# A change to a kernel

A Trainium2 kernel in Tile. Each change is traced through the code before it is run; then its result is given, and at the end why.

## The inputs

From the reference program:

~~~python
D_MODEL = 1024
BATCH = 1
SEQ = 2048
DEPTH = 1
CHUNK = 64
N_PREV_CHUNKS = 8
BAND = N_PREV_CHUNKS + 1
D_MIX = D_MODEL
HEAD_DIM = 64
ATTN_WIDTH = D_MIX // 2
N_ATTN_HEADS = ATTN_WIDTH // HEAD_DIM
CONV_WIDTH = D_MIX // 4
CONV_K = 3
POOL_WIDTH = D_MIX - ATTN_WIDTH - CONV_WIDTH
POOL_WINDOWS = (2, 4, 8, 16)
N_POOL_GROUPS = len(POOL_WINDOWS)
POOL_GROUP = POOL_WIDTH // N_POOL_GROUPS
REL_CLIP = 128
D_IN = 3 * ATTN_WIDTH + 3 * CONV_WIDTH + POOL_WIDTH
D_FF = 4 * D_MODEL
EPS = 1e-6
NEG_INF = -1e30
kernel_name = "hybrid_chunked_attn_conv_pool_trunk"
_drawn_inputs = setup_inputs
def setup_inputs(seed: int = 0) -> dict:
    key = jax.random.key(seed)
    ks = jax.random.split(key, 13)
    f32 = jnp.float32
    L = DEPTH
    x = jax.random.normal(ks[0], (BATCH, SEQ, D_MODEL), f32)
    norm1_g = 1.0 + 0.05 * jax.random.normal(ks[1], (L, D_MODEL), f32)
    w_in = jax.random.normal(ks[2], (L, D_MODEL, D_IN), f32) * D_MODEL ** -0.5
    q_norm_g = 1.0 + 0.05 * jax.random.normal(ks[3], (L, HEAD_DIM), f32)
    k_norm_g = 1.0 + 0.05 * jax.random.normal(ks[4], (L, HEAD_DIM), f32)
    rel_bias = 0.1 * jax.random.normal(ks[5], (L, N_ATTN_HEADS, 2 * REL_CLIP + 1), f32)
    conv_w = jax.random.normal(ks[6], (L, CONV_K, CONV_WIDTH), f32) * CONV_K ** -0.5
    pool_w = jax.random.normal(ks[7], (L, N_POOL_GROUPS, POOL_GROUP, POOL_GROUP), f32) * POOL_GROUP ** -0.5
    pool_scale = 0.5 + 0.1 * jax.random.normal(ks[8], (L, POOL_WIDTH), f32)
    w_out = jax.random.normal(ks[9], (L, D_MIX, D_MODEL), f32) * D_MIX ** -0.5
    norm2_g = 1.0 + 0.05 * jax.random.normal(ks[10], (L, D_MODEL), f32)
    w_mlp1 = jax.random.normal(ks[11], (L, D_MODEL, D_FF), f32) * D_MODEL ** -0.5
    w_mlp2 = jax.random.normal(ks[12], (L, D_FF, D_MODEL), f32) * D_FF ** -0.5
    return {"x": x, "norm1_g": norm1_g, "w_in": w_in, "q_norm_g": q_norm_g,
            "k_norm_g": k_norm_g, "rel_bias": rel_bias, "conv_w": conv_w,
            "pool_w": pool_w, "pool_scale": pool_scale, "w_out": w_out,
            "norm2_g": norm2_g, "w_mlp1": w_mlp1, "w_mlp2": w_mlp2}
def setup_inputs(seed=0):
    import zlib
    import numpy as np
    out = dict(_drawn_inputs(seed))
    spreads = {}
    factors = {'q_norm_g': 8.0, 'k_norm_g': 8.0, 'rel_bias': 8.0}
    for name, (base, spread) in spreads.items():
        noise = np.random.default_rng([zlib.crc32(name.encode()), seed]).standard_normal(out[name].shape)
        drawn = base * np.exp(spread * noise) if base else spread * noise
        out[name] = __import__('jax').numpy.asarray(drawn.astype(out[name].dtype))
    for name, factor in factors.items():
        out[name] = (out[name] * factor).astype(out[name].dtype)
    return out
~~~

## The kernel

This version passes the check below.

~~~python
from contextlib import ExitStack
import concourse.bass as bass
import concourse.tile as tile
from concourse import mybir
from concourse.masks import make_identity
from concourse._compat import with_exitstack
F32 = mybir.dt.float32
F32R = mybir.dt.float32r
F16 = mybir.dt.float16
BF16 = mybir.dt.bfloat16
AF = mybir.ActivationFunctionType
ALU = mybir.AluOpType
AX = mybir.AxisListType
PSUM = bass.MemoryType.PSUM
DRAM = bass.MemoryType.DRAM
P = 128
D = 1024
S = 2048
H = 8
HD = 64
FF = 4096
EPS = 1e-6
NEG = -1e30
TB = 512
NB = S // TB
NT = TB // P
KT = D // P
TM = 1024
PSC = 16384.0
WOPS, RAWS, TMPS = 12, 7, 7
C_G1, C_G2, C_QG, C_KG, C_CW, C_PS, C_FB = 0, 8, 16, 17, 18, 24, 26
NCOL = 34
AHEAD = 1500
WIN = (2, 4, 8, 16)
def weave(tc, main, side):
    n = 0
    while True:
        with tc.high_priority(offset=AHEAD):
            if next(main, StopIteration) is StopIteration:
                break
        for _ in range(3 if n == 0 else n % 2):
            next(side, None)
        n += 1
    for _ in side:
        pass
@with_exitstack
def trunk(ctx, tc, xT, cols, cinv, w_qkv, w_cp, w_out, w1, w2, nbias, pool_w, outT):
    nc = tc.nc
    sc, ve, te, gp, sy = nc.scalar, nc.vector, nc.tensor, nc.gpsimd, nc.sync
    const = ctx.enter_context(tc.tile_pool(name="const", bufs=1))
    dram = ctx.enter_context(tc.tile_pool(name="dram", bufs=1, space=DRAM))
    sm = ctx.enter_context(tc.tile_pool(name="sm", bufs=2))
    low, high = ExitStack(), ExitStack()
    psd = low.enter_context(tc.tile_pool(name="psd", bufs=2, space=PSUM))
    psa = high.enter_context(tc.tile_pool(name="psa", bufs=1, space=PSUM, side="right"))
    wraw = low.enter_context(tc.tile_pool(name="wraw", bufs=3))
    wsp = low.enter_context(tc.tile_pool(name="wsp", bufs=5))
    po = low.enter_context(tc.tile_pool(name="po", bufs=1))
    p1 = high.enter_context(tc.tile_pool(name="p1", bufs=1, side="right"))
    scr = high.enter_context(tc.tile_pool(name="scr", bufs=3, side="right"))
    hd = high.enter_context(tc.tile_pool(name="hd", bufs=2, side="right"))
    def pd(name, tag="d"):
        if tag == "d":
            return psd.tile([P, 512], F32, tag="d", name=name)
        return psa.tile([P, 512], F32, tag=tag, bufs=2, name=name)
    def pbig(name, tag):
        return psa.tile([P, 2, 512], F32, tag=tag, bufs=1, name=name)
    ident = const.tile([P, P], F32, name="ident")
    make_identity(nc, ident)
    col = const.tile([P, NCOL], F32, name="col")
    sy.dma_start(col, cols)
    cin = const.tile([P, 2, 16], F32, name="cin")
    sy.dma_start(cin, cinv)
    ones = const.tile([P, 1], F32, name="ones")
    ve.memset(ones, 1.0)
    ones16 = const.tile([P, 1], BF16, name="ones16")
    ve.memset(ones16, 1.0)
    qgs = const.tile([P, 1], F32, name="qgs")
    ve.scalar_tensor_tensor(out=qgs, in0=col[:, C_QG : C_QG + 1], scalar=0.125, in1=col[:, C_KG : C_KG + 1], op0=ALU.mult, op1=ALU.mult)
    x2d = dram.tile([KT, P, S], F32, name="x2d")
    r2d = dram.tile([NB, P, TB], F32, name="r2d")
    bd = dram.tile([H, P, 640], F32, name="bd")
    kd = dram.tile([H, P, S], F32, name="kd")
    vd = dram.tile([2, H, P, NT * 3 * HD], BF16, name="vd")
    def load_w(src, name, shape):
        raw = wraw.tile([P, 512], F32, tag="raw", name="r" + name)
        sy.dma_start(raw, src)
        w = wsp.tile([P, 2, 512], F32R, tag="w", name=name)
        sc.copy(w[:, 0], raw)
        ve.tensor_tensor(out=w[:, 1], in0=raw, in1=w[:, 0].bitcast(F32), op=ALU.subtract)
        return w.rearrange("p s (a b) -> p s a b", a=shape)
    def mm3(out, ah, al, bh, bl, start, stop):
        te.matmul(out, ah, bh, start=start, stop=False)
        te.matmul(out, ah, bl, start=False, stop=False)
        te.matmul(out, al, bh, start=False, stop=stop)
    def rsqrt(pool, a, n, tag):
        s = pool.tile([P, n], F32, tag=tag + "s", name=tag + "s")
        sc.activation(s, a, AF.Sqrt)
        r = pool.tile([P, n], F32, tag=tag + "r", name=tag + "r")
        ve.reciprocal(r, s)
        t = pool.tile([P, n], F32, tag=tag + "t", name=tag + "t")
        ve.tensor_tensor(out=t, in0=r, in1=r, op=ALU.mult)
        ve.tensor_tensor(out=t, in0=t, in1=a, op=ALU.mult)
        ve.tensor_scalar(t, t, -0.5, 1.5, op0=ALU.mult, op1=ALU.add)
        ve.tensor_tensor(out=r, in0=r, in1=t, op=ALU.mult)
        return r
    def scratch(name):
        return scr.tile([P, 512], F32, tag="s", name=name)
    pw = p1.tile([P, 2, 2, P], F32R, name="pw")
    pwr = scratch("pwr")
    sy.dma_start(pwr[:, :256], pool_w)
    pwv = pwr[:, :256].rearrange("p (j n) -> p j n", j=2)
    sc.copy(pw[:, 0], pwv)
    ve.tensor_tensor(out=pw[:, 1], in0=pwv, in1=pw[:, 0].bitcast(F32), op=ALU.subtract)
    z = p1.tile([P, 2, 2 + TB], F32, name="z")
    uh = p1.tile([P, 2, 16 + TB], F32, name="uh")
    ve.memset(z[:, :, 0:2], 0.0)
    ve.memset(uh[:, :, 0:16], 0.0)
    def bias_tables():
        for h in range(H):
            t = hd.tile([P, 640], F32, tag="bias", bufs=2, name=f"bi{h}")
            ve.memset(t[:, :384], 0.0)
            ve.memset(t[64:128, 0:64], NEG)
            nb = scratch(f"nb{h}")
            sy.dma_start(nb[:, :256], nbias[h])
            ve.tensor_scalar(t[:, 384:640], nb[:, :256], col[:, C_FB + h : C_FB + h + 1], None, op0=ALU.subtract)
            ve.memset(t[0:64, 576:640], NEG)
            sy.dma_start(bd[h], t)
    def sumsq(acc, src, first, pool):
        if first:
            sc.activation(acc, src, AF.Square)
        else:
            q = pool.tile([P, TB + 16], F32, tag="win", bufs=2, name="sq")[:, :TB] if pool is scr else pool.tile([P, 512], F32, tag="sq", bufs=1, name="sq")
            sc.activation(q, src, AF.Square)
            gp.tensor_tensor(out=acc, in0=acc, in1=q, op=ALU.add)
    def token_cols(acc, name):
        t = pd(name)
        for i in range(NT):
            te.matmul(t[:, i : i + 1], acc[:, i * P : (i + 1) * P], ones, start=True, stop=True)
        c = sm.tile([P, NT], F32, tag="ms", name=name + "c")
        ve.tensor_scalar(c, t[:, :NT], 1.0 / D, EPS, op0=ALU.mult, op1=ALU.add)
        return c
    def row_bcast(cs, name):
        t = pd(name)
        for i in range(NT):
            te.matmul(t[:, i * P : (i + 1) * P], cs[:, i : i + 1].broadcast_to([P, P]), ident, start=True, stop=True)
        return t
    cn = const.tile([P, FF // P], F32, name="cn")
    sq2 = const.tile([P, 64], F32, name="sq2")
    def survey():
        def norms(ft, sqs):
            t = pd(f"cn{ft}")
            for half in range(2):
                for kk in range(4):
                    te.matmul(t[:, 0:1], sqs[half][:, kk], ones16, start=half + kk == 0, stop=half == 1 and kk == 3)
            ve.tensor_copy(cn[:, ft : ft + 1], t[:, 0:1])
        last = None
        for ft in range(FF // P):
            sqs = []
            for half in range(2):
                raw = scr.tile([P, 512], F32, tag="x", bufs=3, name=f"pr{ft}_{half}")
                sy.dma_start(raw, w1[ft, half])
                q = scr.tile([P, 4, P], BF16, tag="pq", bufs=4, name=f"pq{ft}_{half}")
                sc.activation(q.rearrange("p a b -> p (a b)"), raw, AF.Square)
                sqs.append(q)
            if last:
                norms(*last)
            last = (ft, sqs)
            yield
        norms(*last)
        for i in range(64):
            raw = scr.tile([P, 512], F32, tag="x", bufs=3, name=f"ps{i}")
            sy.dma_start(raw, w2[i // 16, (i // 2) % 8, i % 2])
            q = scr.tile([P, 512], BF16, tag="pq", bufs=4, name=f"pt{i}")
            sc.activation(q, raw, AF.Square, accum_out=sq2[:, i : i + 1])
            if i % 2:
                yield
    surveyed = survey()
    g2s = const.tile([P, KT], F32, name="g2s")
    sw = const.tile([P, 2], F32, name="sw")
    beta = const.tile([P, 1], F32, name="beta")
    def scales():
        for _ in surveyed:
            pass
        m = const.tile([P, 4], F32, name="m")
        gg = const.tile([P, KT], F32, name="gg")
        ve.tensor_reduce(out=m[:, 0:1], in_=cn, axis=AX.X, op=ALU.max)
        ve.tensor_tensor(out=gg, in0=col[:, C_G2 : C_G2 + KT], in1=col[:, C_G2 : C_G2 + KT], op=ALU.mult)
        ve.tensor_reduce(out=m[:, 1:2], in_=gg, axis=AX.X, op=ALU.max)
        ve.tensor_reduce(out=m[:, 2:3], in_=sq2, axis=AX.X, op=ALU.max)
        for i in range(3):
            t = pd(f"mx{i}")
            te.matmul(t[:, :P], m[:, i : i + 1].broadcast_to([P, P]), ident, start=True, stop=True)
            ve.tensor_reduce(out=m[:, i : i + 1], in_=t[:, :P], axis=AX.X, op=ALU.max)
        ve.tensor_scalar(m[:, 0:3], m[:, 0:3], 1.05, 1e-30, op0=ALU.mult, op1=ALU.max)
        p = const.tile([P, 3], F32, name="p")
        sc.activation(p, m[:, 0:3], AF.Sqrt)
        big = const.tile([P, 3], F32, name="big")
        ve.tensor_scalar(big, p, 16777216.0, None, op0=ALU.mult)
        ve.tensor_tensor(out=p, in0=big, in1=p, op=ALU.add)
        ve.tensor_tensor(out=p, in0=p, in1=big, op=ALU.subtract)
        ve.reciprocal(big, p)
        ve.tensor_scalar(sw[:, 0:1], big[:, 0:1], 8192.0, None, op0=ALU.mult)
        ve.tensor_scalar(sw[:, 1:2], big[:, 2:3], 8192.0, None, op0=ALU.mult)
        ve.tensor_scalar(g2s, col[:, C_G2 : C_G2 + KT], big[:, 1:2], 256.0, op0=ALU.mult, op1=ALU.mult)
        ve.tensor_tensor(out=m[:, 3:4], in0=p[:, 0:1], in1=p[:, 1:2], op=ALU.mult)
        ve.tensor_tensor(out=m[:, 3:4], in0=m[:, 3:4], in1=m[:, 3:4], op=ALU.mult)
        ve.tensor_scalar(m[:, 3:4], m[:, 3:4], 2.0**-17, None, op0=ALU.mult)
        ve.tensor_tensor(out=beta, in0=m[:, 3:4], in1=p[:, 2:3], op=ALU.mult)
    def block(b, prev_out):
        t0 = b * TB
        xgs = [p1.tile([P, 2, TB], F32R, tag="xg", bufs=KT, name=f"xg{b}_{k}") for k in range(KT)]
        acc = p1.tile([P, TB], F32, tag="acc", name=f"acc{b}")
        def load_x(k):
            xr = scr.tile([P, 512], F32, tag="x", bufs=3, name=f"x{b}_{k}")
            sy.dma_start(xr, xT[k * P : (k + 1) * P, t0 : t0 + TB])
            g = col[:, C_G1 + k : C_G1 + k + 1]
            xg = xgs[k]
            sc.activation(xg[:, 0], xr, AF.Copy, scale=g)
            ve.scalar_tensor_tensor(out=xg[:, 1], in0=xr, scalar=g, in1=xg[:, 0].bitcast(F32), op0=ALU.mult, op1=ALU.subtract)
            sumsq(acc, xr, k == 0, scr)
        nrm = {}
        v = p1.tile([P, H, NT, 3, HD], BF16, tag="v", name=f"v{b}")
        def project(c):
            if c != 1:
                bigs = [pbig(f"a{b}_{c}_{i}", "st"[i]) for i in range(2)]
                ac = [bigs[i // 2][:, i % 2] for i in range(4)]
            else:
                ac = [pd(f"a{b}_{c}_{i}", "ad"[i % 2]) for i in range(4)]
            for k in range(KT):
                if c == 0:
                    load_x(k)
                w = load_w(w_qkv[c, k], f"wq{b}_{c}_{k}", 1)
                for i in range(NT):
                    mm3(ac[i], xgs[k][:, 0, i * P : (i + 1) * P], xgs[k][:, 1, i * P : (i + 1) * P], w[:, 0, 0], w[:, 1, 0], k == 0, k == KT - 1)
            return ac
        acq = project(0)
        ms1 = token_cols(acc, f"ms1_{b}")
        rstd = rsqrt(sm, ms1, NT, "r1")
        epsq = sm.tile([P, NT], F32, tag="epsq", name=f"epsq{b}")
        ve.tensor_scalar(epsq, ms1, EPS, None, op0=ALU.mult)
        def normalize(ac, nm):
            ss = sm.tile([P, NT, H], F32, tag="ss", name=f"ss{nm}{b}")
            for i in range(NT):
                q = scratch(f"sq{nm}{b}_{i}")
                sc.activation(q, ac[i], AF.Square)
                ve.tensor_reduce(out=ss[:, i], in_=q.rearrange("p (h d) -> p h d", h=H), axis=AX.X, op=ALU.add)
                ve.tensor_scalar(ss[:, i], ss[:, i], 1.0 / HD, epsq[:, i : i + 1], op0=ALU.mult, op1=ALU.add)
            f = rsqrt(sm, ss.rearrange("p t h -> p (t h)"), NT * H, "rq")
            o = p1.tile([P, NT, TB], F32, tag="n" + nm, name=f"n{nm}{b}")
            for i in range(NT):
                ve.tensor_tensor(
                    out=o[:, i].rearrange("p (h d) -> p h d", h=H),
                    in0=ac[i].rearrange("p (h d) -> p h d", h=H),
                    in1=f[:, i * H : (i + 1) * H].unsqueeze(2).broadcast_to([P, H, HD]),
                    op=ALU.mult,
                )
            return o
        if b == 0:
            bias_tables()
        ack = project(1)
        nrm["q"] = normalize(acq, "q")
        acv = project(2)
        nrm["k"] = normalize(ack, "k")
        R = p1.tile([P, TB], F32, tag="acc", name=f"R{b}")
        for i in range(NT):
            tv = scratch(f"tv{b}_{i}")
            sc.activation(tv, acv[i], AF.Copy, scale=rstd[:, i : i + 1])
            tvh = tv.rearrange("p (h d) -> p h d", h=H)
            ve.tensor_copy(v[:, :, i, 0], tvh)
            ve.tensor_tensor(out=tvh, in0=tvh, in1=v[:, :, i, 0], op=ALU.subtract)
            ve.tensor_copy(v[:, :, i, 1], tvh)
            ve.tensor_tensor(out=v[:, :, i, 2], in0=tvh, in1=v[:, :, i, 1], op=ALU.subtract)
        if b < NB - 1:
            for h in range(H):
                sy.dma_start(vd[b % 2, h], v[:, h].rearrange("p t s d -> p (t s d)"))
        rb = row_bcast(rstd, f"rb{b}")
        sc.copy(R, rb)
        mix = po.tile([P, 2, KT, TB], F32R, tag="mix", name=f"mix{b}")
        def prep(hp):
            nat = {}
            for nm in "kq":
                tp = pd(f"t{nm}{b}_{hp}", "a")
                for i in range(NT):
                    te.transpose(tp[:, i * P : (i + 1) * P], nrm[nm][:, i, hp * P : (hp + 1) * P], ident)
                hi = hd.tile([P, TB], F32R, tag=nm + "hi", bufs=2 if nm == "q" else 1, name=f"{nm}hi{b}_{hp}")
                lo = hd.tile([P, TB], F32R, tag=nm + "lo", bufs=1, name=f"{nm}lo{b}_{hp}")
                if nm == "k":
                    sc.copy(hi, tp)
                    ve.tensor_tensor(out=lo, in0=tp, in1=hi.bitcast(F32), op=ALU.subtract)
                else:
                    sc.activation(hi, tp, AF.Copy, scale=qgs)
                    ve.scalar_tensor_tensor(out=lo, in0=tp, scalar=qgs, in1=hi.bitcast(F32), op0=ALU.mult, op1=ALU.subtract)
                nat[nm] = (hi, lo)
            res = []
            for j in range(2):
                h = 2 * hp + j
                rows = slice(64 * j, 64 * j + 64)
                orow = slice(64 - 64 * j, 128 - 64 * j)
                for part, r in ((0, rows), (1, orow)):
                    sy.dma_start(kd[h, r, t0 : t0 + TB], nat["k"][part][rows].bitcast(F32))
                kx = hd.tile([P, 2 * TB], F32R, tag="kx", bufs=2, name=f"kx{b}_{h}")
                first = 0 if b else TB
                sy.dma_start(kx[:, first:].bitcast(F32), kd[h, :, t0 - TB + first : t0 + TB])
                qs = hd.tile([P, TB], F32R, tag="qs", bufs=2, name=f"qs{b}_{h}")
                for part, r in ((1, rows), (0, orow)):
                    sy.dma_start(qs[r].bitcast(F32), nat["q"][part][rows].bitcast(F32))
                vp = None
                if b:
                    vp = hd.tile([P, NT, 3, HD], BF16, tag="vp", bufs=2, name=f"vp{b}_{h}")
                    sy.dma_start(vp.rearrange("p t s d -> p (t s d)"), vd[(b - 1) % 2, h])
                bi = hd.tile([P, 640], F32, tag="bias", bufs=2, name=f"b{b}_{h}")
                sy.dma_start(bi, bd[h])
                res.append((kx, qs, nat["q"][0][rows], rows, vp, bi))
            return res
        def scores(u, st):
            hp, j, i = u
            h = 2 * hp + j
            kx, qs, qh, rows, vp, bi = st["heads"][j]
            lo_t = max(0, 4 * b + i - 4) - (4 * b - 4)
            nk = (4 + i + 1 - lo_t) * P
            hk = nk // 2
            c0 = lo_t * P
            s = pbig(f"s{b}_{h}_{i}", "s")
            for e in range(2):
                ks = slice(c0 + e * hk, c0 + (e + 1) * hk)
                te.matmul(s[:, e, :hk], qs[:, i * P : (i + 1) * P], kx[:, ks], start=True, stop=False)
                te.matmul(s[:, e, :hk], qh[:, i * P : (i + 1) * P], kx[rows, ks], start=False, stop=True)
            sb = hd.tile([P, 640], F32, tag="sb", bufs=2, name=f"sb{b}_{h}_{i}")
            nmx = sm.tile([P, 1], F32, tag="nmx", bufs=4, name=f"nm{b}_{h}_{i}")
            ve.tensor_tensor_reduce(
                out=sb[:, :nk].rearrange("p (e k) -> p e k", e=2),
                in0=s[:, :, :hk],
                in1=bi[:, 640 - nk :].rearrange("p (e k) -> p e k", e=2),
                scale=-1.0, scalar=3.0e38, op0=ALU.add, op1=ALU.min, accum_out=nmx,
            )
            sc.activation(sb[:, :nk], sb[:, :nk], AF.Exp, bias=nmx, scale=-1.0, accum_out=st["l"][:, i, j : j + 1])
            return sb, lo_t, nk, vp
        def values(u, st, sb, lo_t, nk, vp):
            hp, j, i = u
            h = 2 * hp + j
            pt = pbig(f"pt{b}_{h}_{i}", "t").rearrange("p a b -> p (a b)")
            nkt = nk // P
            for m in range(nkt):
                te.transpose(pt[:, m * P : (m + 1) * P], sb[:, m * P : (m + 1) * P], ident)
            pp = hd.tile([P, 2, 640], F16, tag="pp", name=f"pp{b}_{h}_{i}")
            sc.activation(pp[:, 0, :nk], pt[:, :nk], AF.Copy, scale=PSC)
            ve.scalar_tensor_tensor(out=pp[:, 1, :nk], in0=pt[:, :nk], scalar=PSC, in1=pp[:, 0, :nk], op0=ALU.mult, op1=ALU.subtract)
            for m in range(nkt):
                a = lo_t + m
                vv = vp[:, a] if a < 4 else v[:, h, a - 4]
                ms_ = slice(m * P, (m + 1) * P)
                for r, (pi, vi) in enumerate(((0, 0), (0, 1), (0, 2), (1, 0), (1, 1))):
                    te.matmul(st["y"][:, i, j], pp[:, pi, ms_], vv[:, vi], start=(m == 0 and r == 0), stop=(m == nkt - 1 and r == 4))
            if j == 1 and i == NT - 1:
                rl = sm.tile([P, NT, 2], F32, tag="rl", name=f"rl{b}_{hp}")
                ve.reciprocal(rl, st["l"])
                ve.tensor_scalar(rl, rl, 1.0 / PSC, None, op0=ALU.mult)
                yn = hd.tile([P, NT, 2, HD], F32, tag="yn", bufs=1, name=f"yn{b}_{hp}")
                ve.tensor_tensor(out=yn, in0=st["y"], in1=rl.unsqueeze(3).broadcast_to([P, NT, 2, HD]), op=ALU.mult)
                yt = pd(f"yt{b}_{hp}", "a")
                for i in range(NT):
                    te.transpose(yt[:, i * P : (i + 1) * P], yn[:, i].rearrange("p h d -> p (h d)"), ident)
                sc.copy(mix[:, 0, hp], yt)
                ve.tensor_tensor(out=mix[:, 1, hp], in0=yt, in1=mix[:, 0, hp].bitcast(F32), op=ALU.subtract)
        def attention():
            ready = prep(0)
            yield
            pending = None
            for hp in range(H // 2):
                st = {"heads": ready}
                st["l"] = sm.tile([P, NT, 2], F32, tag="l", name=f"l{b}_{hp}")
                for j in range(2):
                    if j == 1 and hp < H // 2 - 1:
                        ready = prep(hp + 1)
                        yield
                    for i in range(NT):
                        u = (hp, j, i)
                        got = scores(u, st)
                        if pending:
                            values(*pending)
                        if j == 0 and i == 0:
                            st["y"] = pd(f"y{b}_{hp}", "a").rearrange("p (t h d) -> p t h d", t=NT, h=2)
                        pending = (u, st, *got)
                        yield
            values(*pending)
            yield
        def dense(g):
            t = pd(f"cp{b}_{g}")
            for half in range(2):
                w = load_w(w_cp[g, half], f"wc{b}_{g}_{half}", 4)
                for kk in range(4):
                    k = half * 4 + kk
                    mm3(t, w[:, 0, kk], w[:, 1, kk], xgs[k][:, 0], xgs[k][:, 1], k == 0, k == KT - 1)
            return t
        def split(e, src):
            sc.copy(mix[:, 0, e], src)
            ve.tensor_tensor(out=mix[:, 1, e], in0=src, in1=mix[:, 0, e].bitcast(F32), op=ALU.subtract)
        def convpool():
            def windows(j):
                n = TB + 16
                u = uh[:, j]
                sums = []
                prev, w, lo = u, 1, 0
                levels = 2 * j + 2
                for lev in range(levels):
                    o = scr.tile([P, n], F32, tag="win", bufs=2, name=f"w{b}_{j}_{lev}")
                    lo += w
                    r = slice(64, 128) if lev == levels - 1 else slice(0, 128)
                    gp.tensor_tensor(out=o[r, lo:], in0=prev[r, lo:], in1=prev[r, lo - w : n - w], op=ALU.add)
                    sums.append(o)
                    prev, w = o, 2 * w
                mh = scr.tile([P, 2, TB], F32R, tag="mh", bufs=1, name=f"mh{b}_{j}")
                m = scratch(f"m{b}_{j}")
                for half in range(2):
                    r = slice(64 * half, 64 * half + 64)
                    ws = sums[levels - 2 + half]
                    ve.scalar_tensor_tensor(out=m[r], in0=ws[r, 16:], scalar=1.0 / WIN[2 * j + half], in1=u[r, 16:], op0=ALU.mult, op1=ALU.subtract)
                    if b == 0:
                        ve.tensor_tensor(out=m[r, 0:16], in0=ws[r, 16:32], in1=cin[r, j], op=ALU.mult)
                        ve.tensor_tensor(out=m[r, 0:16], in0=m[r, 0:16], in1=u[r, 16:32], op=ALU.subtract)
                sc.copy(mh[:, 0], m)
                ve.tensor_tensor(out=mh[:, 1], in0=m, in1=mh[:, 0].bitcast(F32), op=ALU.subtract)
                return mh
            def mapped(j, mh):
                t = pd(f"pl{b}_{j}")
                mm3(t, pw[:, 0, j], pw[:, 1, j], mh[:, 0], mh[:, 1], True, True)
                g = col[:, C_PS + j : C_PS + j + 1]
                sc.activation(mix[:, 0, 6 + j], t, AF.Copy, scale=g)
                ve.scalar_tensor_tensor(out=mix[:, 1, 6 + j], in0=t, scalar=g, in1=mix[:, 0, 6 + j].bitcast(F32), op0=ALU.mult, op1=ALU.subtract)
            def conv():
                for j in range(2):
                    t = dense(3 * j)
                    hs = scratch(f"hs{b}_{j}")
                    ve.tensor_tensor(out=hs, in0=t, in1=R, op=ALU.mult)
                    yield
                    t = dense(3 * j + 1)
                    gs = scratch(f"gs{b}_{j}")
                    ve.tensor_tensor(out=gs, in0=t, in1=R, op=ALU.mult)
                    if b:
                        ve.tensor_copy(z[:, j, 0:2], z[:, j, TB : TB + 2])
                    ve.tensor_tensor(out=z[:, j, 2:], in0=hs, in1=gs, op=ALU.mult)
                    yy = scratch(f"yc{b}_{j}")
                    cw = [col[:, C_CW + 2 * i + j : C_CW + 2 * i + j + 1] for i in range(3)]
                    sc.activation(yy, z[:, j, 0:TB], AF.Copy, scale=cw[0])
                    ve.scalar_tensor_tensor(out=yy, in0=z[:, j, 1 : TB + 1], scalar=cw[1], in1=yy, op0=ALU.mult, op1=ALU.add)
                    ve.scalar_tensor_tensor(out=yy, in0=z[:, j, 2 : TB + 2], scalar=cw[2], in1=yy, op0=ALU.mult, op1=ALU.add)
                    yield
                    t = dense(3 * j + 2)
                    gb = scratch(f"gb{b}_{j}")
                    ve.tensor_tensor(out=gb, in0=t, in1=R, op=ALU.mult)
                    ve.tensor_tensor(out=yy, in0=yy, in1=gb, op=ALU.mult)
                    split(4 + j, yy)
                    yield
            for j in range(2):
                t = dense(6 + j)
                if b:
                    ve.tensor_copy(uh[:, j, 0:16], uh[:, j, TB : TB + 16])
                ve.tensor_tensor(out=uh[:, j, 16:], in0=t, in1=R, op=ALU.mult)
                yield
            steps = conv()
            for j in range(2):
                mh = windows(j)
                next(steps)
                yield
                next(steps)
                yield
                mapped(j, mh)
            yield from steps
        acc2 = po.tile([P, TB], F32, tag="acc2", name=f"acc2{b}")
        def outproj():
            for d in range(KT):
                t = pd(f"o{b}_{d}")
                xr = po.tile([P, 512], F32, tag="xo", bufs=2, name=f"xo{b}_{d}")
                sy.dma_start(xr, xT[d * P : (d + 1) * P, t0 : t0 + TB])
                for half in (1, 0):
                    w = load_w(w_out[d, half], f"wo{b}_{d}_{half}", 4)
                    for kk in range(4):
                        k = half * 4 + kk
                        mm3(t, w[:, 0, kk], w[:, 1, kk], mix[:, 0, k], mix[:, 1, k], half == 1 and kk == 0, half == 0 and kk == 3)
                ve.tensor_tensor(out=xr, in0=xr, in1=t, op=ALU.add)
                sy.dma_start(x2d[d, :, t0 : t0 + TB], xr)
                sumsq(acc2, xr, d == 0, po)
                yield
        def stats():
            ms2 = token_cols(acc2, f"ms2_{b}")
            r2 = rsqrt(sm, ms2, NT, "r1")
            rb2 = row_bcast(r2, f"rb2{b}")
            r2s = po.tile([P, 512], F32, tag="sq", bufs=1, name=f"r2s{b}")
            sc.copy(r2s, rb2)
            sy.dma_start(r2d[b], r2s)
        def pace(steps):
            for n, _ in enumerate(steps):
                next(surveyed, None)
                if n % 8 == 0:
                    next(surveyed, None)
                yield
        def side():
            yield from prev_out[0]
            c = convpool()
            for _ in range(2):
                next(c)
                yield
            prev_out[1]()
            yield from c
        weave(tc, attention(), pace(side()))
        return outproj(), stats
    prev_out = (iter(()), lambda: None)
    for b in range(NB):
        prev_out = block(b, prev_out)
    scales()
    high.close()
    pm0 = ctx.enter_context(tc.tile_pool(name="pm0", bufs=2, space=PSUM, side="right"))
    xp = ctx.enter_context(tc.tile_pool(name="xp", bufs=28, side="right"))
    wp = ctx.enter_context(tc.tile_pool(name="wp", bufs=WOPS, side="right"))
    rp = ctx.enter_context(tc.tile_pool(name="rp", bufs=RAWS, side="right"))
    sp = ctx.enter_context(tc.tile_pool(name="sp", bufs=TMPS, side="right"))
    def tmp(name):
        return sp.tile([P, 512], F32, tag="t", name=name)
    def split16(src, pool, tag, name, scale=None):
        t = pool.tile([P, 2, 512], F16, tag=tag, name=name)
        if scale is None:
            sc.copy(t[:, 0], src)
            ve.tensor_tensor(out=t[:, 1], in0=src, in1=t[:, 0], op=ALU.subtract)
        else:
            sc.activation(t[:, 0], src, AF.Copy, scale=scale)
            ve.scalar_tensor_tensor(out=t[:, 1], in0=src, scalar=scale, in1=t[:, 0], op0=ALU.mult, op1=ALU.subtract)
        return t
    def weight_sums(srcs, scale, nm):
        raws = []
        for i, src in enumerate(srcs):
            t = rp.tile([P, 512], F32, tag="r", name=f"r{i}_{nm}")
            sy.dma_start(t, src)
            raws.append(t)
        a11, a12, a21, a22 = raws
        s1 = rp.tile([P, 512], F32, tag="r", name=f"s1_{nm}")
        mk = lambda src, op: split16(src, wp, "w", f"{op}_{nm}", scale)
        o = {}
        gp.tensor_tensor(out=s1, in0=a21, in1=a22, op=ALU.add)
        o["a11"] = mk(a11, "a11")
        gp.tensor_tensor(out=a21, in0=a11, in1=a21, op=ALU.subtract)
        o["a12"] = mk(a12, "a12")
        o["s1"] = mk(s1, "s1")
        gp.tensor_tensor(out=s1, in0=s1, in1=a11, op=ALU.subtract)
        o["a22"] = mk(a22, "a22")
        o["s3"] = mk(a21, "s3")
        gp.tensor_tensor(out=a12, in0=a12, in1=s1, op=ALU.subtract)
        o["s2"] = mk(s1, "s2")
        o["s4"] = mk(a12, "s4")
        return o
    def data_sums(b11, b12, b21, b22, mk, nm):
        o = {}
        o["b11"] = mk(b11, "b11")
        t1 = tmp("t1" + nm)
        gp.tensor_tensor(out=t1, in0=b12, in1=b11, op=ALU.subtract)
        gp.tensor_tensor(out=b12, in0=b22, in1=b12, op=ALU.subtract)
        o["b21"] = mk(b21, "b21")
        o["b22"] = mk(b22, "b22")
        gp.tensor_tensor(out=b22, in0=b22, in1=t1, op=ALU.subtract)
        o["t1"] = mk(t1, "t1")
        o["t3"] = mk(b12, "t3")
        gp.tensor_tensor(out=b21, in0=b21, in1=b22, op=ALU.subtract)
        o["t2"] = mk(b22, "t2")
        o["t4"] = mk(b21, "t4")
        return o
    def product(bank, w, xs, start):
        n = len(xs)
        for q in range(n):
            for i, (a, c) in enumerate(((0, 0), (0, 1), (1, 0))):
                te.matmul(bank, w[:, a, q * P : (q + 1) * P], xs[q][:, c], start=start and q == 0 and i == 0, stop=q == n - 1 and i == 2, skip_group_check=not start)
    xd = dram.tile([4, 7, P, 1024], F16, name="xd")
    OPS = ("b11", "t2", "t3", "t1", "b21", "t4", "b22")
    def prepare(tb, k, mk):
        rr = []
        for n in range(2):
            t = tmp(f"rr{tb}_{k}_{n}")
            sy.dma_start(t, r2d[2 * tb + n])
            rr.append(t)
        q = []
        for kk in (k, k + 4):
            for n in range(2):
                t0 = tb * TM + n * 512
                t = rp.tile([P, 512], F32, tag="r", name=f"x2_{tb}_{kk}_{n}")
                sy.dma_start(t, x2d[kk, :, t0 : t0 + 512])
                ve.scalar_tensor_tensor(out=t, in0=t, scalar=g2s[:, kk : kk + 1], in1=rr[n], op0=ALU.mult, op1=ALU.mult)
                q.append(t)
        return data_sums(*q, mk, f"x{tb}_{k}")
    def prepare_direct(tb):
        out = []
        for k in range(4):
            out.append(prepare(tb, k, lambda src, op: split16(src, xp, "x", f"x{op}_{tb}_{k}")))
            yield out
    def prepare_spill(tb, k):
        def mk(src, op):
            t = split16(src, wp, "w", f"y{op}_{tb}_{k}")
            sy.dma_start(xd[k, OPS.index(op)], t.rearrange("p a b -> p (a b)"))
        prepare(tb, k, mk)
    def reload(tb):
        out = [{} for _ in range(4)]
        for i, op in enumerate(OPS):
            for k in range(4):
                t = xp.tile([P, 2, 512], F16, tag="x", name=f"z{op}_{tb}_{k}")
                sy.dma_start(t.rearrange("p a b -> p (a b)"), xd[k, i])
                out[k][op] = t
        return out
    NC = 4
    NU = FF // 256 // NC
    def load(u):
        kind, tb, c, i = u
        nm = f"{kind}{tb}_{c}_{i}"
        if kind == "u":
            ft = 2 * (NU * c + i)
            return weight_sums([w1[ft, 0], w1[ft, 1], w1[ft + 1, 0], w1[ft + 1, 1]], sw[:, 0:1], nm)
        return weight_sums([w2[c, i, 0], w2[c, i, 1], w2[c, i + 4, 0], w2[c, i + 4, 1]], sw[:, 1:2], nm)
    units = [(kind, tb, c, i) for tb in range(S // TM) for c in range(NC) for kind in "ud" for i in range(4)]
    xin = prepare_direct(0)
    nxt = load(units[0])
    for n, _ in enumerate(prev_out[0]):
        if n % 2 == 1:
            X = next(xin)
    prev_out[1]()
    low.close()
    pm1 = ctx.enter_context(tc.tile_pool(name="pm1", bufs=2, space=PSUM))
    ap = ctx.enter_context(tc.tile_pool(name="ap", bufs=1))
    fp = ctx.enter_context(tc.tile_pool(name="fp", bufs=28))
    def bank(i, nm):
        return (pm1 if i == 3 else pm0).tile([P, 512], F32, tag=f"b{i}", name=f"b{i}_{nm}")
    def up(u, w, X):
        nm = "_".join(map(str, u))
        b = [bank(i, nm) for i in range(4)]
        xs = lambda op: [X[k][op] for k in range(4)]
        product(b[0], w["a11"], xs("b11"), True)
        u2 = tmp("u2" + nm)
        sc.copy(u2, b[0])
        product(b[1], w["s2"], xs("t2"), True)
        ve.tensor_tensor(out=u2, in0=b[1], in1=u2, op=ALU.add)
        product(b[2], w["s3"], xs("t3"), True)
        u3 = tmp("u3" + nm)
        ve.tensor_tensor(out=u3, in0=b[2], in1=u2, op=ALU.add)
        product(b[3], w["s1"], xs("t1"), True)
        ve.tensor_tensor(out=u3, in0=b[3], in1=u3, op=ALU.add)
        product(b[0], w["a12"], xs("b21"), False)
        product(b[2], w["a22"], xs("t4"), False)
        c21 = tmp("c21" + nm)
        ve.tensor_tensor(out=c21, in0=b[2], in1=u2, op=ALU.add)
        product(b[3], w["s4"], xs("b22"), False)
        ve.tensor_tensor(out=u2, in0=b[3], in1=u2, op=ALU.add)
        c11 = tmp("c11" + nm)
        for src, dst in ((b[0], c11), (u3, u3), (c21, c21), (u2, u2)):
            sc.activation(dst, src, AF.Relu, scale=2.0**-19)
            sc.activation(dst, dst, AF.Square)
        return data_sums(c11, u2, c21, u3, lambda src, op: split16(src, fp, "f", f"f{op}_{nm}"), nm)
    def down(u, w, F, acc):
        _, tb, c, dp = u
        nm = "_".join(map(str, u))
        b = [bank(i, nm) for i in range(4)]
        xs = lambda op: [f[op] for f in F]
        c11, u2, a22, a21, a12 = [acc[:, i, dp] for i in range(5)]
        def add(a, bk, fresh=False):
            if fresh and c == 0:
                sc.copy(a, bk)
            else:
                ve.tensor_tensor(out=a, in0=a, in1=bk, op=ALU.add)
        product(b[0], w["a11"], xs("b11"), True)
        add(u2, b[0], True)
        product(b[1], w["s2"], xs("t2"), True)
        add(u2, b[1])
        product(b[2], w["s3"], xs("t3"), True)
        add(a22, b[2], True)
        product(b[3], w["s1"], xs("t1"), True)
        add(a22, b[3])
        product(b[0], w["a12"], xs("b21"), False)
        add(c11, b[0], True)
        product(b[2], w["a22"], xs("t4"), False)
        add(a21, b[2], True)
        product(b[3], w["s4"], xs("b22"), False)
        add(a12, b[3], True)
        if c == NC - 1:
            for a in (a22, a21, a12):
                gp.tensor_tensor(out=a, in0=a, in1=u2, op=ALU.add)
            for a, dh, n in ((c11, 0, 0), (a22, 1, 1), (a21, 1, 0), (a12, 0, 1)):
                d, t0 = dp + 4 * dh, tb * TM + n * 512
                x = tmp(f"xe{nm}_{dh}_{n}")
                sy.dma_start(x, x2d[d, :, t0 : t0 + 512])
                ve.scalar_tensor_tensor(out=x, in0=a, scalar=beta, in1=x, op0=ALU.mult, op1=ALU.add)
                sy.dma_start(outT[d * P : (d + 1) * P, t0 : t0 + 512], x)
    for n, u in enumerate(units):
        kind, tb, c, i = u
        w = nxt
        if n + 1 < len(units):
            nxt = load(units[n + 1])
        if kind == "u":
            if i == 0:
                F = []
                if c == 0:
                    acc = ap.tile([P, 5, 4, 512], F32, tag="acc", name=f"acc{tb}")
            F.append(up(u, w, X))
            if c == NC - 1 and i == 3 and tb == 0:
                Xn = reload(1)
        else:
            down(u, w, F, acc)
            if tb == 0 and c == 1:
                prepare_spill(1, i)
            if c == NC - 1 and i == 3 and tb == 0:
                X = Xn
def kernel(**inputs):
    import numpy as np
    import concourse.bacc as bacc
    from concourse.bass_utils import run_bass_kernel_spmd
    a = {k: np.asarray(v) for k, v in inputs.items()}
    f32 = np.float32
    w_in = a["w_in"][0]
    o = 1536
    cg = lambda base, j: w_in[:, base + 128 * j : base + 128 * (j + 1)]
    groups = []
    for j in range(2):
        groups += [cg(o + 512, j), cg(o + 256, j), cg(o, j)]
    groups += [cg(o + 768, j) for j in range(2)]
    def pack_cols(w, ncol):
        k, n = w.shape
        return np.ascontiguousarray(w.reshape(k // 512, 4, 128, n // 128, 128).transpose(3, 0, 2, 1, 4)).reshape(n // 128, k // 512, 128, 512)
    w_cp = np.stack([pack_cols(np.ascontiguousarray(g), 1)[0] for g in groups])
    w_qkv = np.ascontiguousarray(w_in[:, :1536].reshape(8, 128, 3, 512).transpose(2, 0, 1, 3))
    w_out = pack_cols(a["w_out"][0], 1)
    w1 = pack_cols(a["w_mlp1"][0], 1)
    w2 = np.ascontiguousarray(a["w_mlp2"][0].reshape(4, 4, 2, 128, 8, 128).transpose(0, 4, 2, 3, 1, 5)).reshape(4, 8, 2, 128, 512)
    cols = np.zeros((128, NCOL), f32)
    cols[:, C_G1 : C_G1 + 8] = a["norm1_g"][0].reshape(8, 128).T
    cols[:, C_G2 : C_G2 + 8] = a["norm2_g"][0].reshape(8, 128).T
    cols[:, C_QG] = np.tile(a["q_norm_g"][0], 2)
    cols[:, C_KG] = np.tile(a["k_norm_g"][0], 2)
    for i in range(3):
        for j in range(2):
            cols[:, C_CW + 2 * i + j] = a["conv_w"][0, i, 128 * j : 128 * (j + 1)]
    for j in range(2):
        cols[:, C_PS + j] = a["pool_scale"][0, 128 * j : 128 * (j + 1)]
    rb = a["rel_bias"][0]
    for h in range(H):
        cols[:, C_FB + h] = rb[h, 256]
    dist = np.arange(128)[:, None] + 128 - np.arange(256)[None, :]
    nbias = np.ascontiguousarray(rb[:, np.clip(dist, -128, 128) + 128])
    pw = np.zeros((128, 2, 128), f32)
    for g in range(4):
        r = slice(64 * (g % 2), 64 * (g % 2) + 64)
        pw[r, g // 2, r] = a["pool_w"][0, g]
    cinv = np.zeros((128, 2, 16), f32)
    for g in range(4):
        cinv[64 * (g % 2) : 64 * (g % 2) + 64, g // 2] = f32(1) / np.minimum(np.arange(16) + 1, WIN[g]).astype(f32)
    arrays = {
        "xT": np.ascontiguousarray(a["x"][0].T),
        "cols": cols,
        "cinv": cinv,
        "w_qkv": w_qkv,
        "w_cp": w_cp,
        "w_out": w_out,
        "w1": w1,
        "w2": w2,
        "nbias": nbias,
        "pool_w": pw.reshape(128, 256),
    }
    nc = bacc.Bacc("TRN2", target_bir_lowering=False, num_devices=1)
    args = {n: nc.dram_tensor(n, v.shape, mybir.dt.from_np(v.dtype), kind="ExternalInput").ap() for n, v in arrays.items()}
    args["outT"] = nc.dram_tensor("outT", (D, S), F32, kind="ExternalOutput").ap()
    with tile.TileContext(nc, schedule_with_timeline_sim=True) as tc:
        trunk(tc, **args)
    r = run_bass_kernel_spmd(nc, [arrays], core_ids=[0])
    return np.ascontiguousarray(r.results[0]["outT"].T)[None]
~~~

## The check

Each version is built for the chip and then run in the instruction-level simulator with its race detector on. The run must end, and the outputs must be finite and agree with the reference within bounds. A version can fail by a data race, a semaphore race, a deadlock, NaN or inf, wrong values, a read of memory that it has not written, or a refusal by the build. The simulator fills memory that was never written with NaN and refuses most reads of bytes that still belong to an earlier tile. Tile gives a tile its slot at its first write; tiles of one tag take their slots in the order in which the code first writes them, while other ready work may be reordered; a deadlock over slots is found when the kernel is built.

## Change 1, to the kernel above

~~~diff
--- before.py
+++ after.py
@@ -30,19 +30,28 @@
 WOPS, RAWS, TMPS = 12, 7, 7
 C_G1, C_G2, C_QG, C_KG, C_CW, C_PS, C_FB = 0, 8, 16, 17, 18, 24, 26
 NCOL = 34
-AHEAD = 1500
 WIN = (2, 4, 8, 16)
-def weave(tc, main, side):
-    n = 0
-    while True:
-        with tc.high_priority(offset=AHEAD):
-            if next(main, StopIteration) is StopIteration:
-                break
-        for _ in range(3 if n == 0 else n % 2):
+class InOrder:
+    def __init__(self, tc):
+        self.tc, self.last = tc, None
+        self.seen = len(tc.nc.cur_bb.bb.instructions)
+    def mark(self):
+        new = self.tc.nc.cur_bb.bb.instructions[self.seen :]
+        self.seen += len(new)
+        for ins in new:
+            if ins.engine == self.tc.nc.tensor.engine:
+                if self.last is not None:
+                    self.tc.add_manual_dep(ins, self.last, mybir.DependencyInfo(mybir.DependencyClass.NoSync, mybir.DependencyReason.DATA), reason="order")
+                self.last = ins.name
+def weave(tc, main, side, share):
+    order = InOrder(tc)
+    for n in main:
+        order.mark()
+        for _ in range(n * share):
             next(side, None)
-        n += 1
+            order.mark()
     for _ in side:
-        pass
+        order.mark()
 @with_exitstack
 def trunk(ctx, tc, xT, cols, cinv, w_qkv, w_cp, w_out, w1, w2, nbias, pool_w, outT):
     nc = tc.nc
@@ -62,7 +71,7 @@
     def pd(name, tag="d"):
         if tag == "d":
             return psd.tile([P, 512], F32, tag="d", name=name)
-        return psa.tile([P, 512], F32, tag=tag, bufs=2, name=name)
+        return psa.tile([P, 512], F32, tag=tag, name=name)
     def pbig(name, tag):
         return psa.tile([P, 2, 512], F32, tag=tag, bufs=1, name=name)
     ident = const.tile([P, P], F32, name="ident")
@@ -226,7 +235,7 @@
                 bigs = [pbig(f"a{b}_{c}_{i}", "st"[i]) for i in range(2)]
                 ac = [bigs[i // 2][:, i % 2] for i in range(4)]
             else:
-                ac = [pd(f"a{b}_{c}_{i}", "ad"[i % 2]) for i in range(4)]
+                ac = [pd(f"a{b}_{c}_{i}", "adyd"[i]) for i in range(4)]
             for k in range(KT):
                 if c == 0:
                     load_x(k)
@@ -336,16 +345,21 @@
             )
             sc.activation(sb[:, :nk], sb[:, :nk], AF.Exp, bias=nmx, scale=-1.0, accum_out=st["l"][:, i, j : j + 1])
             return sb, lo_t, nk, vp
-        def values(u, st, sb, lo_t, nk, vp):
+        def flip(u, st, sb, lo_t, nk, vp):
             hp, j, i = u
             h = 2 * hp + j
             pt = pbig(f"pt{b}_{h}_{i}", "t").rearrange("p a b -> p (a b)")
-            nkt = nk // P
-            for m in range(nkt):
+            for m in range(nk // P):
                 te.transpose(pt[:, m * P : (m + 1) * P], sb[:, m * P : (m + 1) * P], ident)
             pp = hd.tile([P, 2, 640], F16, tag="pp", name=f"pp{b}_{h}_{i}")
             sc.activation(pp[:, 0, :nk], pt[:, :nk], AF.Copy, scale=PSC)
             ve.scalar_tensor_tensor(out=pp[:, 1, :nk], in0=pt[:, :nk], scalar=PSC, in1=pp[:, 0, :nk], op0=ALU.mult, op1=ALU.subtract)
+            return u, st, pp, lo_t, nk // P, vp
+        def values(u, st, pp, lo_t, nkt, vp):
+            hp, j, i = u
+            h = 2 * hp + j
+            if j == 0 and i == 0:
+                st["y"] = pd(f"y{b}_{hp}", "y").rearrange("p (t h d) -> p t h d", t=NT, h=2)
             for m in range(nkt):
                 a = lo_t + m
                 vv = vp[:, a] if a < 4 else v[:, h, a - 4]
@@ -358,33 +372,41 @@
                 ve.tensor_scalar(rl, rl, 1.0 / PSC, None, op0=ALU.mult)
                 yn = hd.tile([P, NT, 2, HD], F32, tag="yn", bufs=1, name=f"yn{b}_{hp}")
                 ve.tensor_tensor(out=yn, in0=st["y"], in1=rl.unsqueeze(3).broadcast_to([P, NT, 2, HD]), op=ALU.mult)
-                yt = pd(f"yt{b}_{hp}", "a")
-                for i in range(NT):
-                    te.transpose(yt[:, i * P : (i + 1) * P], yn[:, i].rearrange("p h d -> p (h d)"), ident)
-                sc.copy(mix[:, 0, hp], yt)
-                ve.tensor_tensor(out=mix[:, 1, hp], in0=yt, in1=mix[:, 0, hp].bitcast(F32), op=ALU.subtract)
+                return hp, yn
+        def finish(hp, yn):
+            yt = pd(f"yt{b}_{hp}", "a")
+            for i in range(NT):
+                te.transpose(yt[:, i * P : (i + 1) * P], yn[:, i].rearrange("p h d -> p (h d)"), ident)
+            sc.copy(mix[:, 0, hp], yt)
+            ve.tensor_tensor(out=mix[:, 1, hp], in0=yt, in1=mix[:, 0, hp].bitcast(F32), op=ALU.subtract)
         def attention():
             ready = prep(0)
-            yield
-            pending = None
-            for hp in range(H // 2):
-                st = {"heads": ready}
-                st["l"] = sm.tile([P, NT, 2], F32, tag="l", name=f"l{b}_{hp}")
-                for j in range(2):
-                    if j == 1 and hp < H // 2 - 1:
-                        ready = prep(hp + 1)
-                        yield
-                    for i in range(NT):
-                        u = (hp, j, i)
-                        got = scores(u, st)
-                        if pending:
-                            values(*pending)
-                        if j == 0 and i == 0:
-                            st["y"] = pd(f"y{b}_{hp}", "a").rearrange("p (t h d) -> p t h d", t=NT, h=2)
-                        pending = (u, st, *got)
-                        yield
-            values(*pending)
-            yield
+            yield 2
+            scored = flipped = done = None
+            units = [(hp, j, i) for hp in range(H // 2) for j in range(2) for i in range(NT)]
+            for u in units + [None, None]:
+                if u:
+                    hp, j, i = u
+                    if j == 0 and i == 0:
+                        st = {"heads": ready}
+                        st["l"] = sm.tile([P, NT, 2], F32, tag="l", name=f"l{b}_{hp}")
+                    got = (u, st, *scores(u, st))
+                else:
+                    got = None
+                yield 1
+                if done and (u is None or (j == 1 and i == NT - 1)):
+                    finish(*done)
+                    done = None
+                if flipped:
+                    done = values(*flipped) or done
+                flipped = flip(*scored) if scored else None
+                scored = got
+                yield 1
+                if u and j == 0 and i == NT - 1 and hp < H // 2 - 1:
+                    ready = prep(hp + 1)
+                    yield 0
+            finish(*done)
+            yield 0
         def dense(g):
             t = pd(f"cp{b}_{g}")
             for half in range(2):
@@ -392,6 +414,8 @@
                 for kk in range(4):
                     k = half * 4 + kk
                     mm3(t, w[:, 0, kk], w[:, 1, kk], xgs[k][:, 0], xgs[k][:, 1], k == 0, k == KT - 1)
+                    if kk % 2 and k < KT - 1:
+                        yield
             return t
         def split(e, src):
             sc.copy(mix[:, 0, e], src)
@@ -430,11 +454,11 @@
                 ve.scalar_tensor_tensor(out=mix[:, 1, 6 + j], in0=t, scalar=g, in1=mix[:, 0, 6 + j].bitcast(F32), op0=ALU.mult, op1=ALU.subtract)
             def conv():
                 for j in range(2):
-                    t = dense(3 * j)
+                    t = yield from dense(3 * j)
                     hs = scratch(f"hs{b}_{j}")
                     ve.tensor_tensor(out=hs, in0=t, in1=R, op=ALU.mult)
                     yield
-                    t = dense(3 * j + 1)
+                    t = yield from dense(3 * j + 1)
                     gs = scratch(f"gs{b}_{j}")
                     ve.tensor_tensor(out=gs, in0=t, in1=R, op=ALU.mult)
                     if b:
@@ -446,14 +470,14 @@
                     ve.scalar_tensor_tensor(out=yy, in0=z[:, j, 1 : TB + 1], scalar=cw[1], in1=yy, op0=ALU.mult, op1=ALU.add)
                     ve.scalar_tensor_tensor(out=yy, in0=z[:, j, 2 : TB + 2], scalar=cw[2], in1=yy, op0=ALU.mult, op1=ALU.add)
                     yield
-                    t = dense(3 * j + 2)
+                    t = yield from dense(3 * j + 2)
                     gb = scratch(f"gb{b}_{j}")
                     ve.tensor_tensor(out=gb, in0=t, in1=R, op=ALU.mult)
                     ve.tensor_tensor(out=yy, in0=yy, in1=gb, op=ALU.mult)
                     split(4 + j, yy)
                     yield
             for j in range(2):
-                t = dense(6 + j)
+                t = yield from dense(6 + j)
                 if b:
                     ve.tensor_copy(uh[:, j, 0:16], uh[:, j, TB : TB + 16])
                 ve.tensor_tensor(out=uh[:, j, 16:], in0=t, in1=R, op=ALU.mult)
@@ -461,10 +485,9 @@
             steps = conv()
             for j in range(2):
                 mh = windows(j)
-                next(steps)
-                yield
-                next(steps)
-                yield
+                for _ in range(8):
+                    next(steps)
+                    yield
                 mapped(j, mh)
             yield from steps
         acc2 = po.tile([P, TB], F32, tag="acc2", name=f"acc2{b}")
@@ -478,6 +501,8 @@
                     for kk in range(4):
                         k = half * 4 + kk
                         mm3(t, w[:, 0, kk], w[:, 1, kk], mix[:, 0, k], mix[:, 1, k], half == 1 and kk == 0, half == 0 and kk == 3)
+                        if kk == 1 or (kk == 3 and half == 1):
+                            yield
                 ve.tensor_tensor(out=xr, in0=xr, in1=t, op=ALU.add)
                 sy.dma_start(x2d[d, :, t0 : t0 + TB], xr)
                 sumsq(acc2, xr, d == 0, po)
@@ -491,19 +516,18 @@
             sy.dma_start(r2d[b], r2s)
         def pace(steps):
             for n, _ in enumerate(steps):
-                next(surveyed, None)
-                if n % 8 == 0:
+                if n % 4 == 0 or n % 32 == 1:
                     next(surveyed, None)
                 yield
         def side():
             yield from prev_out[0]
             c = convpool()
-            for _ in range(2):
+            for _ in range(8):
                 next(c)
                 yield
             prev_out[1]()
             yield from c
-        weave(tc, attention(), pace(side()))
+        weave(tc, attention(), pace(side()), 1)
         return outproj(), stats
     prev_out = (iter(()), lambda: None)
     for b in range(NB):
@@ -616,7 +640,7 @@
     xin = prepare_direct(0)
     nxt = load(units[0])
     for n, _ in enumerate(prev_out[0]):
-        if n % 2 == 1:
+        if n % 8 == 7:
             X = next(xin)
     prev_out[1]()
     low.close()
~~~

### Trace

1. The diff, in order.
- `AHEAD` and the priority context go. `InOrder` adds a NoSync edge from each TensorE instruction to the one traced before it. `weave` takes its side step count from what `main` yields.
- `pd` for tags other than "d" loses `bufs=2`, so "a" gets the pool's 1. A new tag "y" appears.
- `project(1)` uses tags "adyd".
- `values` splits into `flip` (`pt`, `pp`), `values` (`y`, `yn`) and `finish` (`yt`, `mix`).
- `attention` becomes a three-stage pipeline. `prep(hp+1)` follows unit (hp,0,3).
- `dense` and `outproj` yield inside their groups. `convpool` counts 8 steps, and `side` counts 8.
- `pace` slows the survey. The last `outproj` is drained with `n % 8 == 7`.

2. PSUM space. `psa` holds "s" 2 banks, "t" 2, "a" 1 and "y" 1, which is 6. `psd` holds "d" 2. The sum is 8 of 8, as before, and `pm0` later takes the same 6 (b0, b1, b2 times 2).

3. Can `project(1)` get its four banks? "adyd" takes a, d, y, d: one a, one y, two d. All four banks stay held until `normalize(ack, "k")` reads them. In between only `project(2)` runs on TensorE, on "s" and "t", which `normalize(acq, "q")` has already read. `row_bcast` wants "d" after `normalize(ack)`. Nothing in the middle needs a held bank.

4. Edge direction in `add_manual_dep(ins, self.last, ...)`. The signature is from_inst, then the name of the other instruction; the described `issue_after` edges likewise run from the later instruction to the one awaited. Here `ins` is newer and `self.last` is older, so the chain follows trace order and has no cycle by itself. The question left is whether trace order is feasible with the slots, since TensorE can no longer slip around a blocked tile.

5. Pipeline by hand, units numbered 0 to 31. Trip n emits `scores(n)`, then `values(n-2)`, then `flip(n-1)`. Trip 0: scores only. Trip 1: `flip(0)`. Trip 2: `values(0)` creates `st["y"]`, then `flip(1)`. Trip 32 (None): `values(30)`, `flip(31)`. Trip 33: `values(31)` sets `done`, and `flipped` becomes None. `finish(*done)` closes it. No unit is lost, and `done = values(*flipped) or done` keeps the pair over None returns.

6. Slots of that pipeline.
- `sb` (2): at trip n, sb(n) is written while sb(n-1) waits for its flip. Two live.
- `pp` (2): `values(n-2)` comes before `flip(n-1)` writes. Fits.
- "s" and "t": each is read by the instructions right after it.
- "y": first written at trip 8hp+2, read into `yn` at trip 8hp+9; the next one starts at 8hp+10. One bank suffices.
- `l` (2): l(hp) is read at trip 8hp+9, l(hp+1) starts at 8hp+8, l(hp+2) at 8hp+16. Fits.
- `yn` (1): written at 8hp+9, read by `finish` at 8hp+15, next written at 8hp+17. For hp=3, written at trip 33 after hp=2 finished at trip 31.
- "a" (1): `tk`, `tq` and `yt` are each evacuated before the next is written in trace order.

7. Does `prep(hp+1)` wait on work behind it in the TensorE chain? It follows trip 8hp+3. Its `kx`, `qs` and `bias` loads for head 2hp+3 need the slots of head 2hp+1, still to be scored; its `vp` for head 2hp+2 needs the slot that `values(hp,0,3)` frees at trip 8hp+5. The prep transposes wait only on "a", whose evacuation writes `khi`/`klo` (freed by the `kd` stores of hp), `qhi` (slot of hp-1, scored) and `qlo` (freed by the `qs` load of head 2hp+1, whose slot was released by `scores(hp-1,1,3)`), or, where the bank held a `yt`, `mix` (step 8). All of that lies earlier in trace. A load whose slot is not free does not hold the other ready DMAs back, as ready work may be reordered. The suspicion closes.

8. `mix` has one buffer, and `outproj` of block b-1 reads the old one from inside block b's side stream. Is the first write of mix{b} traced before the last old read? That would be a cycle over the slot. `outproj` yields per d: half 1 at kk=1 and kk=3, half 0 at kk=1, then at the end: 4, so 32 steps. Side steps granted: 2 after `prep(0)`, then 1 after scores and 1 after flip. `finish` for hp=0 runs in trip 15 after that trip's first grant: 2 + 15·2 + 1 = 33. So 33 steps are traced before `finish(0)`, and 32 exhaust `outproj`. The margin is one step. The side stream's own `mix` writes (`mapped`, `split`) come after `yield from prev_out[0]`. The order holds for b = 1, 2, 3; block 0 has no predecessor.

9. Step counts in `convpool`. `dense` yields at kk=1 and kk=3 unless k=7: k=1, 3, 5, so 3, plus the caller's 1 makes 4. The two pool denses take 8, matching `range(8)` in `side`, so `prev_out[1]()` runs with no dense open and with `acc2` complete. `conv` has 12 steps per j. Eight advance through dense 0 and 1, `mapped(0)`, eight more through dense 2 and 3, `mapped(1)`, and 8 remain. Order of `scratch` tiles is m0, hs0, gs0, yy0, m1, gb0, hs1, gs1, yy1, gb1, unchanged, with at most three live; attention takes no `scratch`.

10. "d" with groups open across yields: one open dense or `outproj` tile, plus a `norms` tile that `ve.tensor_copy` empties before the next. Two slots suffice. Does a second group clear the open one's bits? The Trainium skill's PSUM page says `first_mm` clears bits over one 2 KiB bank; each tile is its own bank, so the open sum stays. The groups inside `y` run one after another, each closed before the next starts.

11. Weights: one `w` tile per half stays live over a yield, with five in `wsp`; attention does not call `load_w`. `xo` and `acc2` are used in the old order.

12. Survey: 64 yields in all. `pace` gives 9 per 32 steps: block 0 has 32 steps (9), the others 64 (18 each), 63 in total. `scales` drains the rest, so `cn` and `sq2` are complete before reading. The last `outproj` has n = 7, 15, 23, 31: four `next(xin)`, matching four k, so `X` is complete.

13. Weighing. The riskiest new access is the `finish` write into single-buffered `mix`, closed by 33 steps against 32. The strict TensorE chain is feasible because every slot is released earlier in trace than the first TensorE write needing it. What remains is how the builder treats a long chain of manual edges, which the printed lines use with the described signature. The forecast is a pass.

Verdict before the run: it passes the check (chance of passing: 85 in 100).

### Result

The version passed the check.

## Why change 1 passed

A near version deadlocked:

~~~text
DeadlockException: Deadlock detected!
Tile vp1_4_3981 (needed by I-3982, InstDMACopy from kernel.py::320) is waiting for a slot of tag 'vp' of pool 'hd' (bufs=2); all of that tag's slots are held by vp1_2_3343, vp1_3_3354.
Tile mix1_2987 (needed by I-3827, InstTensorCopy from kernel.py::380) is waiting for a slot of tag 'mix' of pool 'po' (bufs=1); all of that tag's slots are held by mix0_784.
Tile b1_5_3994 (needed by I-3995, InstDMACopy from kernel.py::322) is waiting for a slot of tag 'bias' of pool 'hd' (bufs=2); all of that tag's slots are held by b1_3_3356, b1_4_3983.
[cut]
~~~

From that version to this one:

~~~diff
--- before.py
+++ after.py
@@ -395,8 +395,9 @@
                     got = None
                 yield 1
-                if done:
+                if done and (u is None or (j == 1 and i == NT - 1)):
                     finish(*done)
+                    done = None
                 if flipped:
-                    done = values(*flipped)
+                    done = values(*flipped) or done
                 flipped = flip(*scored) if scored else None
                 scored = got
~~~

The tightest place is the first write of `mix{b}`. Tag `mix` has one slot, and block b's side stream still reads the previous `mix` in `outproj`. The new TensorE chain makes matmuls run in traced order, so every old read must be traced ahead of any TensorE instruction that waits on the new write.

`if done and (u is None or (j == 1 and i == NT - 1))` holds `finish(0)` until trip 15. By then 2 + 15·2 + 1 = 33 side steps are traced, and `outproj` needs 32. `done = values(*flipped) or done` carries the pair across the trips between.

The near version ran `finish(0)` at trip 10, after 2 + 10·2 + 1 = 23 steps, with 9 `outproj` steps still untraced. The message says `mix1` waits for a slot held by `mix0`. Likely the rest follows: `yt` stays in the single "a" bank, the transposes of `prep(2)`, after trip 11, wait for that bank, and the last 6 `outproj` steps are chained behind them. The `vp1_4` and `b1_5` waits are that `prep`'s loads, stuck behind heads not yet finished.

The deciding rule comes from the code (one slot, the chain) and the message.

The trace in hindsight. Step 8 decided it: its count of 33 against 32 is correct, and the near version's deadlock over `mix` shows that this margin matters. One sentence of step 8 is too strong: a first write of `mix{b}` traced before the last old read is not by itself a cycle, because that write is not on TensorE; the cycle closes only when a TensorE instruction that waits on the write is chained ahead of an old read. In this version the next user of the "a" bank after `finish(0)` is `prep(3)`, after trip 19 and 2 + 20·2 = 42 steps, so one step is the margin of a stricter test than the deadlock needs. The result settles two doubts: step 4's reading of the direction of `add_manual_dep`, which rested on the described signature, and step 13's doubt about how the builder treats a long chain of manual edges. Both held in the build and the simulator; nothing was run on a chip.

To carry over. When a change pins TensorE to traced order, count for each single-slot tile how many steps of the other stream are traced before its first write, and compare that with the steps that still read the old tile.
